# A change to a kernel

A Trainium2 kernel in raw Bass. Each change is traced through the code before it is run; then its result is given, and at the end why.

## The inputs

From the reference program:

~~~python
D_MODEL = 1024
BATCH = 1
SEQ = 1024
DEPTH = 1
DEC_BATCH = 1
DEC_SEQ = 32
PAST_LEN = 2048
CHUNK = 64
HEAD_DIM = 64
N_SB_HEADS = 8
N_SWA_HEADS = 8
N_SWA_KV_HEADS = 2
SWA_GROUP = N_SWA_HEADS // N_SWA_KV_HEADS
WINDOW = 128
N_BAND = WINDOW // CHUNK + 1
SB_BLOCK = 128
SB_WIDTH = N_SB_HEADS * HEAD_DIM
SWA_WIDTH = N_SWA_HEADS * HEAD_DIM
SWA_KV_WIDTH = N_SWA_KV_HEADS * HEAD_DIM
MIX_WIDTH = SB_WIDTH + SWA_WIDTH
IN_WIDTH = 3 * SB_WIDTH + SWA_WIDTH + 2 * SWA_KV_WIDTH
SPLITS = (SB_WIDTH, 2 * SB_WIDTH, 3 * SB_WIDTH, 3 * SB_WIDTH + SWA_WIDTH,
          3 * SB_WIDTH + SWA_WIDTH + SWA_KV_WIDTH)
N_KEYS = 128
N_EXPERTS = N_KEYS * N_KEYS
N_PEER_HEADS = 8
PEER_QUERY_DIM = 256
PEER_HALF = PEER_QUERY_DIM // 2
PEER_TOPK = 16
PEER_BLOCK = 128
RMS_EPS = 1e-6
kernel_name = 'stickbreak_swa_peer_streaming_step'
_drawn_inputs = setup_inputs
def setup_inputs(seed: int = 0) -> dict:
    key = jax.random.key(seed)
    ks = jax.random.split(key, 20)
    def nrm(k, shape, scale):
        return jax.random.normal(k, shape, jnp.float32) * scale
    return {
        'x_prompt': nrm(ks[0], (BATCH, SEQ, D_MODEL), 1.0),
        'x_sample': nrm(ks[1], (DEC_BATCH, DEC_SEQ, D_MODEL), 1.0),
        'cache_sb_k': nrm(ks[2], (DEPTH, DEC_BATCH, PAST_LEN, N_SB_HEADS, HEAD_DIM), 1.0),
        'cache_sb_v': nrm(ks[3], (DEPTH, DEC_BATCH, PAST_LEN, N_SB_HEADS, HEAD_DIM), 1.0),
        'cache_swa_k': nrm(ks[4], (DEPTH, DEC_BATCH, WINDOW, N_SWA_KV_HEADS, HEAD_DIM), 1.0),
        'cache_swa_v': nrm(ks[5], (DEPTH, DEC_BATCH, WINDOW, N_SWA_KV_HEADS, HEAD_DIM), 1.0),
        'norm_mix': 1.0 + nrm(ks[6], (DEPTH, D_MODEL), 0.1),
        'w_in': nrm(ks[7], (DEPTH, D_MODEL, IN_WIDTH), D_MODEL ** -0.5),
        'swa_sinks': nrm(ks[8], (DEPTH, N_SWA_HEADS), 1.0),
        'norm_sb_out': 1.0 + nrm(ks[9], (DEPTH, SB_WIDTH), 0.1),
        'norm_swa_out': 1.0 + nrm(ks[10], (DEPTH, SWA_WIDTH), 0.1),
        'w_out': nrm(ks[11], (DEPTH, MIX_WIDTH, D_MODEL), MIX_WIDTH ** -0.5),
        'norm_ffn': 1.0 + nrm(ks[12], (DEPTH, D_MODEL), 0.1),
        'w_peer_q': nrm(ks[13], (DEPTH, D_MODEL, N_PEER_HEADS * PEER_QUERY_DIM), D_MODEL ** -0.5),
        'peer_keys_1': nrm(ks[14], (DEPTH, N_KEYS, PEER_HALF), PEER_HALF ** -0.5),
        'peer_keys_2': nrm(ks[15], (DEPTH, N_KEYS, PEER_HALF), PEER_HALF ** -0.5),
        'peer_u': nrm(ks[16], (DEPTH, N_EXPERTS, D_MODEL), D_MODEL ** -0.5),
        'peer_v': nrm(ks[17], (DEPTH, N_EXPERTS, D_MODEL), 0.5),
        'norm_final': 1.0 + nrm(ks[18], (D_MODEL,), 0.1),
    }
def setup_inputs(seed=0):
    import zlib
    import numpy as np
    out = dict(_drawn_inputs(seed))
    spreads = {}
    factors = {}
    for name, (base, spread) in spreads.items():
        noise = np.random.default_rng([zlib.crc32(name.encode()), seed]).standard_normal(out[name].shape)
        drawn = base * np.exp(spread * noise) if base else spread * noise
        out[name] = __import__('jax').numpy.asarray(drawn.astype(out[name].dtype))
    for name, factor in factors.items():
        out[name] = (out[name] * factor).astype(out[name].dtype)
    return out
~~~

## The kernel

This version passes the check below. Parts that the changes do not touch are left out, as marked.

~~~python
from contextlib import ExitStack
import numpy as np
import concourse.bass as bass
from concourse import mybir
ALU = mybir.AluOpType
ACT = mybir.ActivationFunctionType
AXX = mybir.AxisListType.X
F32 = mybir.dt.float32
U32 = mybir.dt.uint32
P = 128
DM = 1024
DK = DM // P
SEQ = 1024
NT = SEQ // P
TS = 32
TOK = SEQ + TS
PAST = 2048
HD = 64
NH = 8
SBW = NH * HD
WIN = 128
CHUNK = 64
KVW = 2 * HD
INW = 3 * SBW + SBW + 2 * KVW
C_QSB, C_KV, C_QSW, C_KVSW, C_END = 0, 4, 12, 16, 18
NATW = 2 * SBW + 2 * KVW
PH = 8
TOPK = 16
NKEY = 128
QH = 128
EPS = 1e-6
SCALE = HD ** -0.5
MASKED = -1e30
FAR = 1e32
LOWEST = -3.0e38
RING = 7
COPIES = P // TS
PART = TOPK // COPIES
def constants():
    s = np.arange(P)
    suffix = (s[:, None] >= s[None, :]).astype(np.float32)
    before = (s[:, None] < s[None, :]).astype(np.float32)
    c = {
        "ident": np.eye(P, dtype=np.float32),
        "neg_suffix": -suffix,
        "neg_ones": -np.ones((P, P), np.float32),
        "visible": before,
        "hidden": ((1 - before) * np.float32(MASKED)).astype(np.float32),
        "iota": np.tile(np.concatenate([s[:TOPK] * TOPK, s[:TOPK]]).astype(np.float32), (P, 1)),
    }
    q, k = np.arange(P), np.arange(2 * P) - P
    lo = (q // CHUNK) * CHUNK - WIN
    seen = (k[None, :] >= lo[:, None]) & (k[None, :] < lo[:, None] + WIN + CHUNK)
    c["dist"] = np.where(seen, np.abs(q[:, None] - k[None, :]), FAR).astype(np.float32)
    qs, ks = np.arange(TS), np.arange(WIN + TS) - WIN
    c["dist_sample"] = np.abs(qs[:, None] - ks[None, :]).astype(np.float32)
    c["fold"] = np.tile(np.eye(TS, dtype=np.float32), (P // TS, 1))
    return c
def rsqrt_guess(nc, act, mean, work, out):
    nc.scalar.activation(work, mean, ACT.Ln)
    act.drain()
    return nc.scalar.activation(out, work, ACT.Exp, scale=-0.5)
def rsqrt_newton(nc, dve, mean, guess, work, out):
# ... lines 64 to 69 left out
    return nc.vector.tensor_tensor(out, work, guess, ALU.mult)
def hold(engine, sem, value):
    engine.wait_ge(sem, value)
    engine.nop(nofuse=True)
def projection_phase(nc, io, w_q, w_out, s_w_late):
    with ExitStack() as ctx:
        sb = lambda name, shape: ctx.enter_context(nc.sbuf_tensor(name, shape, F32))
        ps = lambda name, shape: ctx.enter_context(nc.psum_tensor(name, shape, F32))
        sem = lambda name: ctx.enter_context(nc.semaphore(name))
        ident = sb("p1_ident", [P, P])
# ... lines 80 to 83 left out
        xnT = sb("xnT", [P, DK, TOK])
# ... lines 85 to 130 left out
        def _(sp):
            sp.dma_start(ident[:], io["ident"]).then_inc(s_const, 16)
            sp.dma_start(g_mix[:], io["norm_mix"].rearrange("o (k p) -> p (o k)", p=P),
                         allow_slow_non_contiguous=True).then_inc(s_const, 16)
            for t in range(NT + 1):
                if t >= 4:
                    sp.wait_ge(s_xT, t - 3)
                rows, src = (P, io["x_prompt"][t * P:(t + 1) * P, :]) if t < NT else (TS, io["x_sample"])
                sp.dma_start(x_in[0:rows, t % 4, :], src).then_inc(s_x[t % 4], 16)
            def load_w(c, s):
                src = io["w_in"].rearrange("(k p) n -> p k n", p=P)[:, :, bass.ds(c * P, P)]
                sp.dma_start(w[:, s, :, :], src).then_inc(s_w[s], 16)
            load_w(0, 0)
            load_w(1, 1)
            for late, name, done in ((w_q, "w_peer_q", s_w_late[0]), (w_out, "w_out", s_w_late[1])):
                sp.dma_start(late[:], io[name].rearrange("(k p) n -> p k n", p=P)).then_inc(done, 16)
            with sp.Fori(0, C_END // 2 - 1) as pair:
                for s in range(2):
                    sp.wait_ge(s_mm, pair * 2 + (s + 1))
                    load_w(pair * 2 + (s + 2), s)
        @block.scalar
        def _(act):
            act.preload_act_table_set("natural_log_exp_and_others")
            def square(t, s, turn, rows):
                act.wait_ge(s_x[s], (turn + 1) * 16)
                nc.scalar.activation(squares[0:rows, s % 2, :], x_in[0:rows, s, :], ACT.Square,
                                     accum_out=stat[0:rows, s, 0:1]).then_inc(s_sq, 1)
                act.wait_ge(s_mean, t + 1)
                rsqrt_guess(nc, act, stat[0:rows, s, 1:2], stat[0:rows, s, 2:3],
                            stat[0:rows, s, 3:4]).then_inc(s_guess, 1)
            tiles(act, square)
            act.sem_inc(s_evA, 2)
            def evacuate(c, s, pair, kv, lo):
                act.wait_ge(s_mm, c + 1)
                act.wait_ge(s_st[s], pair * 16)
                act.wait_ge(s_tr, {C_QSB: 2, C_QSW: 10, C_KVSW: 10}[lo] if kv is None or lo == C_KVSW else kv + 1)
                scale = SCALE if kv is None else 1.0
                nc.scalar.activation(stage[:, s, 0:512], acc[s][:, 0:512], ACT.Copy, scale=scale)
                nc.scalar.activation(stage[:, s, SEQ:TOK], acc[s][:, 1024:1024 + TS], ACT.Copy,
                                     scale=scale).then_inc(s_evA, 1)
            columns(act, [evacuate])
        @block.vector
        def _(dve):
            dve.sem_inc(s_xnT, 2)
            dve.wait_ge(s_const, 32)
            def normalise(t, s, turn, rows):
                dve.wait_ge(s_sq, t + 1)
                nc.vector.tensor_scalar(stat[0:rows, s, 1:2], stat[0:rows, s, 0:1], 1.0 / DM, EPS,
                                        ALU.mult, ALU.add).then_inc(s_mean, 1)
                dve.wait_ge(s_guess, t + 1)
                rsqrt_newton(nc, dve, stat[0:rows, s, 1:2], stat[0:rows, s, 3:4], stat[0:rows, s, 4:5],
                             stat[0:rows, s, 5:6])
                dve.drain()
                nc.vector.tensor_scalar(x_in[0:rows, s, :], x_in[0:rows, s, :], stat[0:rows, s, 5:6],
                                        None, ALU.mult).then_inc(s_xs, 1)
            def scale_turned(t, s, rows):
                dve.wait_ge(s_xT, t + 1)
                out = xnT[:, :, bass.ds(t * P, P)] if rows == P else xnT[:, :, SEQ:TOK]
                src = acc[s % 2][:, 0:DM].rearrange("p (k t) -> p k t", k=DK)[:, :, 0:rows]
                nc.vector.tensor_tensor(out, src, g_mix[:].unsqueeze(2).broadcast_to([P, DK, rows]),
                                        ALU.mult).then_inc(s_xnT, 1)
            tiles(dve, normalise, scale_turned)
            dve.sem_inc(s_evD, 2)
            def evacuate(c, s, pair, kv, lo):
                dve.wait_ge(s_mm, c + 1)
                dve.wait_ge(s_st[s], pair * 16)
                dve.wait_ge(s_tr, {C_QSB: 2, C_QSW: 10, C_KVSW: 10}[lo] if kv is None or lo == C_KVSW else kv + 1)
                nc.vector.tensor_scalar(stage[:, s, 512:1024], acc[s][:, 512:1024],
                                        SCALE if kv is None else 1.0, None, ALU.mult).then_inc(s_evD, 1)
            def natural(c, s, pair, kv, lo):
                if kv is None:
                    return
                dve.wait_ge(s_tr, kv + 3)
                dve.wait_ge(s_ns[s], (pair - lo // 2) * 32 if lo == C_KV else (C_QSW - C_KV) // 2 * 32)
                nc.vector.tensor_copy(nat[:, s, 0:NT, :], turn[:].rearrange("p (t n) -> p t n", t=NT))
                nc.vector.tensor_copy(nat[0:TS, s, NT, :], acc[s][0:TS, 1152:1280]).then_inc(s_nat, 1)
            columns(dve, [evacuate, natural])
        @block.tensor
        def _(pe):
            pe.wait_ge(s_const, 32)
            def turn_x(t, s, turn, rows):
                pe.wait_ge(s_xs, t + 1)
                pe.wait_ge(s_xnT, t + 1)
                for k in range(DK):
                    last = nc.tensor.transpose(acc[s % 2][:, k * P:k * P + rows], x_in[0:rows, s, k * P:(k + 1) * P],
                                               ident[0:rows, 0:rows])
                last.then_inc(s_xT, 1)
            tiles(pe, turn_x)
            pe.sem_inc(s_tr, 2)
            pe.wait_ge(s_xnT, 2 + NT + 1)
            def project(c, s, pair, kv, lo):
                pe.wait_ge(s_w[s], (pair + 1) * 16)
                pe.wait_ge(s_evA, c + 1)
                pe.wait_ge(s_evD, c + 1)
                if kv is None or lo == C_KVSW:
                    if lo != C_QSB:
                        pe.wait_ge(s_nat, C_QSW - C_KV)
                elif s == 1:
                    pe.wait_ge(s_nat, kv - 1)
                for a, b in ((0, 512), (512, 1024), (SEQ, TOK)):
                    for k in range(DK):
                        last = nc.tensor.matmul(acc[s][:, a:b], w[:, s, k, :], xnT[:, k, a:b],
                                                start=(k == 0), stop=(k == DK - 1))
                last.then_inc(s_mm, 1)
            def turn_natural(c, s, pair, kv, lo):
                if kv is None:
                    return
                pe.wait_ge(s_evA, c + 3)
                pe.wait_ge(s_evD, c + 3)
                pe.wait_ge(s_nat, kv)
                for t in range(NT):
                    nc.tensor.transpose(turn[:, t * P:(t + 1) * P], stage[:, s, t * P:(t + 1) * P], ident[:])
                nc.tensor.transpose(acc[s][0:TS, 1152:1280], stage[:, s, SEQ:TOK], ident[:]).then_inc(s_tr, 1)
            columns(pe, [project, turn_natural])
        @block.gpsimd
        def _(pool):
            def store(c, s, pair, kv, lo):
                pool.wait_ge(s_evA, c + 3)
                pool.wait_ge(s_evD, c + 3)
                pool.dma_start(io["projT"][c, :, :], stage[:, s, :]).then_inc(s_st[s], 16)
            def store_natural(c, s, pair, kv, lo):
                if kv is None:
                    return
                pool.wait_ge(s_nat, kv + 1)
                col = bass.ds(kv * P, P)
                pool.dma_start(io["nat"][0:SEQ, col].rearrange("(t p) n -> p t n", p=P),
                               nat[:, s, 0:NT, :]).then_inc(s_ns[s], 16)
                pool.dma_start(io["nat"][SEQ:TOK, col], nat[0:TS, s, NT, :]).then_inc(s_ns[s], 16)
            columns(pool, [store, store_natural])
            for s in range(2):
                pool.wait_ge(s_st[s], C_END // 2 * 16)
                pool.wait_ge(s_ns[s], NATW // P // 2 * 32)
def blocks_of(t):
    return t + 1 if t < NT else 1 + PAST // P
def steps_of(t):
    return 2 * blocks_of(t) if t < NT else blocks_of(t)
STEP0 = [sum(steps_of(a) for a in range(t)) for t in range(NT + 2)]
def route_slot(t, head):
    return 4 * head - 22 if t == 0 else t * P - 54 + 9 * head
def tail_slot(t):
    return route_slot(t, 0) - 23
def window_slot(t, w):
    return tail_slot(t) - 20 + 4 * w
def step_slot(t, e):
    return window_slot(t, 0) - 2 - 4 * (steps_of(t) - e)
FIRST_SLOT = step_slot(0, 0) - 8
GATHERS = (NT + 1) * P - 3 * TS
LAST_SLOT = GATHERS + 24
STEP_AT = {step_slot(t, e): (t, e) for t in range(NT + 1) for e in range(steps_of(t))}
WINDOW_AT = {window_slot(t, w): (t, w) for t in range(NT + 1) for w in range(4)}
TAIL_AT = {tail_slot(t): t for t in range(NT + 1)}
ROUTE_AT = {route_slot(t, head): (t, head) for t in range(NT + 1) for head in range(PH)}
GROUP_AT = {(g + 1) * TS: g for g in range(GATHERS // TS)}
X_AT = {TS * (g - 1) + 2 * b if g else 2 * b - 18: (g, b) for g in range(GATHERS // TS) for b in range(2)}
FINISH_AT = {min((t + 1) * P, GATHERS): t for t in range(NT + 1)}
def fused_phase(nc, io, w_q, w_out, s_w):
    with ExitStack() as ctx:
        def sb(name, shape, dt=F32):
            return ctx.enter_context(nc.sbuf_tensor("f_" + name, shape, dt))
        ps = lambda name, shape: ctx.enter_context(nc.psum_tensor("f_" + name, shape, F32))
        sem = lambda name: ctx.enter_context(nc.semaphore("f_" + name))
        ident = sb("ident", [P, P])
        neg_suffix = sb("neg_suffix", [P, P])
        neg_ones = sb("neg_ones", [P, P])
        visible = sb("visible", [P, P])
        hidden = sb("hidden", [P, P])
        fold = sb("fold", [P, TS])
        iota = sb("iota", [P, 2, TOPK])
        sinks = sb("sinks", [P, NH])
        g_out = sb("g_out", [P, DK])
# ... lines 301 to 318 left out
        xnT = sb("xnT", [P, DK, P])
# ... lines 320 to 334 left out
        packed = sb("packed", [P, TOPK, 2])
        idx = sb("idx", [P, 2, PH, TOPK], U32)
        gates = sb("gates", [P, 2, PH, TOPK])
        uv = sb("uv", [P, RING, 2 * DM])
        x_rep = sb("x_rep", [P, 2, DM])
        hid = sb("hid", [P, 4, PART])
        act_hid = sb("act_hid", [P, 2, PART])
        gate_fold = sb("gate_fold", [P, 4, PART, TS])
        diag = sb("diag", [P, 2, PART, TS])
        y = sb("y", [P, DM])
        y_part = sb("y_part", [P, DM])
        y_stat = sb("y_stat", [P, 6])
        y_acc = ps("y_acc", [P, DM])
        z = ps("z", [P, DM])
        q_ps = ps("q_ps", [P, 512])
        sel_ps = ps("sel_ps", [P, 512])
        o_sb = ps("o_sb", [P, 512])
        o_sw = ps("o_sw", [P, 512])
# ... lines 353 to 356 left out
        S = {n: sem(n) for n in names}
        S_UV = [sem(f"uv{i}") for i in range(RING)]
        S_Q = [sem(f"q_pad{i}") for i in range(2)]
        S_K = [sem(f"kT{i}") for i in range(2)]
        S_V = [sem(f"v{i}") for i in range(2)]
        block = ctx.enter_context(nc.Block())
        def rows_of(t):
            return P if t < NT else TS
        def tokens_of(t):
            return slice(t * P, t * P + rows_of(t))
        def step(t, e):
            return (STEP0[t] + e, *(divmod(e, t + 1) if t < NT else (0, e)))
        def keys_of(t, b):
            return P if t < NT or b else TS
        def half_loads(t, e):
            if t < NT:
                return STEP0[t] // 2 + e // 2 + 1
            return STEP0[NT] // 2 + e + 1
        def first_key(t):
            return 0 if t else P
        def last_key(t):
            return 2 * P if t < NT else WIN + TS
        def window_blocks(t):
            return ((1, P),) if t == 0 else ((0, P), (1, rows_of(t)))
        def dv_loads(t):
            return 3 * t + 2
        def expert_of(n):
            g, s = divmod(n, TS)
            return (g, g // 4, g % 4, *divmod(s, PART))
        @block.sync
        def _(sync):
            for dst, src in ((ident, "ident"), (neg_suffix, "neg_suffix"), (neg_ones, "neg_ones"), (visible, "visible"),
# ... lines 389 to 392 left out
            for dst, g in ((g_out[:, 0:4], "norm_sb_out"), (g_out[:, 4:8], "norm_swa_out"), (g_ffn[:], "norm_ffn")):
                sync.dma_start(dst, io[g].rearrange("o (k p) -> p (o k)", p=P),
                               allow_slow_non_contiguous=True).then_inc(S["const"], 16)
            sync.dma_start(g_final[:], io["norm_final"].partition_broadcast(P)).then_inc(S["const"], 16)
            for f in range(2):
# ... lines 398 to 405 left out
            def load_step_q(t):
                for f in range(2):
                    if t:
                        hold(sync, S["zs"], 4 * t - 2 + 2 * f)
                    load_q(t, f, 2 * f)
            def load_window_q(t, f, steps):
                hold(sync, S["z"], STEP0[t] + steps)
                load_q(t, f, C_QSW + 2 * f)
# ... lines 414 to 470 left out
            def load_x(t):
                hold(sync, S["tm"], t + 1)
                src = io["x_prompt"][tokens_of(t), :] if t < NT else io["x_sample"]
                sync.dma_start(merged[0:rows_of(t), :], src).then_inc(S["x_in"], 16)
            def store_h(t):
                hold(sync, S["h"], t + 1)
                sync.dma_start(io["h"][tokens_of(t), :], merged[0:rows_of(t), :]).then_inc(S["h_out"], 16)
# ... lines 478 to 484 left out
            def store_y(t):
                hold(sync, S["y_out"], t + 1)
                dst = io["y_prompt"][0, tokens_of(t), :] if t < NT else io["y_sample"][0, :, :]
                sync.dma_start(dst, y_part[0:rows_of(t), :]).then_inc(S["y_stored"], 16)
# ... lines 489 to 500 left out
            for n in range(FIRST_SLOT, LAST_SLOT):
# ... lines 502 to 531 left out
                if 8 <= n < 8 + 2 * len(copies) and n % 2 == 0:
                    dst, src = copies[n // 2 - 4]
                    sync.dma_start(dst, src).then_inc(S["copies"], 16)
            sync.wait_ge(S["copies"], 160)
            sync.wait_ge(S["y_stored"], (NT + 1) * 16)
        @block.gpsimd
        def _(pool):
            nc.gpsimd.memset(q_pad[:], 0.0).then_inc(S["zeroed"], 1)
            hold(pool, S["const"], 14 * 16)
            def routed_by(tick):
                g, t, j, head, _ = expert_of(4 * tick)
                return t * PH + head + 1
            def spread_gates(tick):
                g, t, j, head, _ = expert_of(4 * tick)
                if tick >= 4:
                    pool.wait_ge(S["diag"], (tick - 3) * 2)
                full = [P, PART, TS]
                nc.gpsimd.tensor_tensor(gate_fold[:, tick % 4, :, :], fold[:].unsqueeze(1).broadcast_to(full),
                                        gates[:, t % 2, head, j * PART:(j + 1) * PART].unsqueeze(2).broadcast_to(full),
                                        ALU.mult).then_inc(S["gate_fold"], 1)
            hold(pool, S["routed"], 1)
            spread_gates(0)
            for n in range(GATHERS):
                g, t, j, head, rank = expert_of(n)
                if rank == 0:
                    hold(pool, S["routed"], t * PH + head + 1)
                if rank == 3 and n + 1 < GATHERS:
                    hold(pool, S["routed"], routed_by(n // 4 + 1))
                    spread_gates(n // 4 + 1)
                if n >= RING:
                    hold(pool, S["vmm"], n - RING + 1)
                k = j * PART + rank
                pool.indirect_dma_start(uv[:, n % RING, :], None, io["peer_uv"],
                                        bass.IndirectOffsetOnAxis(ap=idx[:, t % 2, head, k:k + 1], axis=0),
                                        ).then_inc(S_UV[n % RING], 16)
        @block.scalar
        def _(act):
            act.preload_act_table_set("natural_log_exp_and_others")
            act.wait_ge(S["keys_turn"], 1)
            nc.scalar.activation(keysT[:].rearrange("p f n -> p (f n)"), q_ps[:, 0:2 * NKEY],
                                 ACT.Copy).then_inc(S["keys_copied"], 1)
            table = ["log"]
            def log_table():
                if table[0] != "log":
                    act.preload_act_table_set("natural_log_exp_and_others")
                    table[0] = "log"
            def z_of(t, e):
                s, f, b = step(t, e)
                return z[0:keys_of(t, b), (e % 2) * 512:(e % 2) * 512 + (512 if t < NT else 256)]
# ... lines 581 to 629 left out
            def merged_guess(t):
                rows = rows_of(t)
                act.wait_ge(S["mean2"], t + 1)
                log_table()
                rsqrt_guess(nc, act, stat[0:rows, 1, :], stat[0:rows, 2, :], stat[0:rows, 3, :]).then_inc(S["guess2"], 1)
            def merged_scale(t):
                rows = rows_of(t)
                act.wait_ge(S["mB"], t + 1)
                nc.scalar.activation(merged[0:rows, 0:512], o_sb[0:rows, :], ACT.Copy,
                                     scale=stat[0:rows, 5, 0:1]).then_inc(S["mA"], 1)
            def h_square(t):
                rows = rows_of(t)
                act.wait_ge(S["h"], t + 1)
                nc.scalar.activation(xn[0:rows, :], merged[0:rows, :], ACT.Square,
                                     accum_out=stat[0:rows, 0, 0:1]).then_inc(S["ssh"], 1)
# ... lines 645 to 650 left out
            def xn_turned(t):
                act.wait_ge(S["tx"], t + 1)
                if t:
                    act.wait_ge(S["q"], t * PH)
                    act.wait_ge(S["x_mm"], 8 * t)
                for k in range(DK):
                    turned, out = z[:, k * P:k * P + rows_of(t)], xnT[:, k, :]
                    if t == NT:
                        turned = turned.unsqueeze(1).broadcast_to([P, COPIES, TS])
                        out = out.rearrange("p (c t) -> p c t", c=COPIES)
                    last = nc.scalar.activation(out, turned, ACT.Copy, scale=g_ffn[:, k:k + 1])
                last.then_inc(S["xTe"], 1)
            def copy_x(g, b):
                act.wait_ge(S["x_mm"], 2 * g + b + 1)
                if g >= 2:
                    act.wait_ge(S["dot"], (g - 1) * TS)
                nc.scalar.activation(x_rep[:, g % 2, b * 512:(b + 1) * 512], o_sw[:], ACT.Copy).then_inc(S["x_rep"], 1)
            def copy_q(r):
                act.wait_ge(S["q"], r + 1)
                if r:
                    act.wait_ge(S["qt"], r)
                nc.scalar.activation(q[:], q_ps[:, 0:2 * QH], ACT.Copy).then_inc(S["qe"], 1)
            def copy_qT(r):
                act.wait_ge(S["qt"], r + 1)
                if r:
                    act.wait_ge(S["scores"], r)
                nc.scalar.activation(qT[:].rearrange("p f t -> p (f t)"), q_ps[:, 0:2 * P], ACT.Copy).then_inc(S["qTe"], 1)
            def exp_gate(r):
                act.wait_ge(S["best"], r + 1)
                nc.scalar.activation(gate[:], best[:], ACT.Exp, bias=total[:, 0:1],
                                     accum_out=total[:, 1:2]).then_inc(S["gate_exp"], 1)
            def experts(batch):
                tick, first = batch // 2, batch % 2 * 2
                act.wait_ge(S["dot"], (batch + 1) * 2)
                table[0] = "gelu"
                nc.scalar.activation(act_hid[:, tick % 2, first:first + 2], hid[:, tick % 4, first:first + 2], ACT.Gelu)
                act.wait_ge(S["gate_fold"], tick + 1)
                if tick >= 2:
                    act.wait_ge(S["vmm"], (batch - 3) * 2)
                act.drain()
                for i in range(first, first + 2):
                    made = nc.scalar.activation(diag[:, tick % 2, i, :], gate_fold[:, tick % 4, i, :], ACT.Copy,
                                                scale=act_hid[:, tick % 2, i:i + 1])
                made.then_inc(S["diag"], 1)
            def group_out(g):
                act.wait_ge(S["vmm"], (g + 1) * TS)
                if g:
                    act.wait_ge(S["y_fold"], 2 * g)
                if g and g % 4 == 0:
                    act.wait_ge(S["y_stored"], g // 4 * 16)
                nc.scalar.activation(y_part[:], y_acc[:], ACT.Copy).then_inc(S["y_ev"], 1)
            def square(t):
                rows = rows_of(t)
                act.wait_ge(S["added"], 2 * min(4 * t + 4, GATHERS // TS))
                nc.scalar.activation(y_part[0:rows, :], y[0:rows, :], ACT.Square,
                                     accum_out=y_stat[0:rows, 0:1]).then_inc(S["squares"], 1)
            def guess(t):
                rows = rows_of(t)
                act.wait_ge(S["mean"], t + 1)
                log_table()
                rsqrt_guess(nc, act, y_stat[0:rows, 1:2], y_stat[0:rows, 2:3], y_stat[0:rows, 3:4]).then_inc(S["guess"], 1)
# ... lines 712 to 737 left out
        def _(dve):
            dve.wait_ge(S["const"], 14 * 16)
            def dot(n):
                g = n // TS
                tick = n // PART
                if n % TS == 0:
                    dve.wait_ge(S["x_rep"], 2 * g + 2)
                dve.wait_ge(S_UV[n % RING], (n // RING + 1) * 16)
                row_u = uv[:, n % RING, 0:DM]
                nc.vector.tensor_tensor_reduce(row_u, row_u, x_rep[:, g % 2, :], 1.0, 0.0, ALU.mult, ALU.add,
                                               hid[:, tick % 4, n % PART:n % PART + 1]).then_inc(S["dot"], 1)
            def keep(t, e):
                s, f, b = step(t, e)
                keys, width = keys_of(t, b), 512 if t < NT else 256
                if s:
                    dve.wait_ge(S["tri"], s)
                if b == 1 and t == NT:
                    nc.vector.memset(later[:, 0:width], 0.0)
                    dve.drain()
                    nc.vector.tensor_copy(later[0:TS, 0:width], sp[0:TS, 0:width])
                elif b == 1:
                    nc.vector.tensor_copy(later, sp)
                elif b:
                    nc.vector.tensor_tensor(later[:, 0:width], later[:, 0:width], sp[:, 0:width], ALU.add)
                if b:
                    dve.drain()
                if e == 0 and t:
                    dve.wait_ge(S["tx"], t)
                dve.wait_ge(S["ln"], s + 1)
                made = nc.vector.scalar_tensor_tensor(sp[0:keys, 0:width], z[0:keys, (e % 2) * 512:(e % 2) * 512 + width],
                                                      0.0, soft[0:keys, 0:width], ALU.max, ALU.add)
                if b == 0:
                    dve.drain()
                    n = rows_of(t)
                    view = sp[0:keys, 0:width].rearrange("p (h q) -> p h q", q=n)
                    made = nc.vector.tensor_tensor(view, view, visible[0:keys, 0:n].unsqueeze(1).broadcast_to(
                        [keys, width // n, n]), ALU.mult)
                made.then_inc(S["sp"], 1)
# ... lines 776 to 810 left out
            def merged_mean(t):
                rows = rows_of(t)
                dve.wait_ge(S["ssq"], t + 1)
                nc.vector.tensor_scalar(stat[0:rows, 1, :], stat[0:rows, 0, :], 1.0 / 512, EPS,
                                        ALU.mult, ALU.add).then_inc(S["mean2"], 1)
# ... lines 816 to 822 left out
            def merged_turned(t):
                rows = rows_of(t)
                dve.wait_ge(S["tm"], t + 1)
                nc.vector.tensor_tensor(mergedT[:, :, 0:rows], z[:].rearrange("p (k t) -> p k t", k=DK)[:, :, 0:rows],
                                        g_out[:].unsqueeze(2).broadcast_to([P, DK, rows]), ALU.mult).then_inc(S["mTe"], 1)
            def residual(t):
                rows = rows_of(t)
                dve.wait_ge(S["op"], t + 1)
                dve.wait_ge(S["x_in"], t * 16 + 16)
                nc.vector.tensor_tensor(merged[0:rows, :], z[0:rows, :], merged[0:rows, :], ALU.add).then_inc(S["h"], 1)
# ... lines 833 to 893 left out
            def pack(r):
# ... lines 895 to 901 left out
                nc.vector.scalar_tensor_tensor(packed[:, :, 0], chosen[:, 0, :], float(NKEY), chosen[:, 1, :],
                                               ALU.mult, ALU.add)
                nc.vector.tensor_scalar(packed[:, :, 1], gate[:], total[:, 2:3], None, ALU.mult).then_inc(S["packed"], 1)
            def spread(r):
                t, head = divmod(r, PH)
                n = TOPK if t < NT else PART
                dve.wait_ge(S["sel"], r + 1)
                if t >= 2:
                    dve.wait_ge(S["gate_fold"], (t - 1) * TS - PH + head + 1)
                of = sel_ps[:, 0:2 * n].rearrange("p (k two) -> p k two", two=2)
                nc.vector.tensor_copy(idx[:, t % 2, head, 0:n], of[:, :, 0])
                nc.vector.tensor_copy(gates[:, t % 2, head, 0:n], of[:, :, 1]).then_inc(S["routed"], 1)
            def add(g, b):
                rows = slice(g % 4 * TS, (g % 4 + 1) * TS)
                cols = slice(b * 512, (b + 1) * 512)
                dve.wait_ge(S["y_fold"], 2 * g + b + 1)
                dve.wait_ge(S["h_in"], (g // 4 + 1) * 16)
                nc.vector.tensor_tensor(y[rows, cols], sel_ps[rows, :], y[rows, cols], ALU.add).then_inc(S["added"], 1)
            def mean(t):
                rows = rows_of(t)
                dve.wait_ge(S["squares"], t + 1)
                nc.vector.tensor_scalar(y_stat[0:rows, 1:2], y_stat[0:rows, 0:1], 1.0 / DM, EPS,
                                        ALU.mult, ALU.add).then_inc(S["mean"], 1)
# ... lines 925 to 955 left out
        def _(pe):
# ... lines 957 to 1084 left out
                                               ident[0:rows, 0:rows])
                last.then_inc(S["tx"], 1)
            def copies_of_x(g, b, n):
                t = g // 4
                pe.wait_ge(S["xTe"], t + 1)
                pe.wait_ge(S["msw"], sum(slot < n for slot in TAIL_AT))
                if g or b:
                    pe.wait_ge(S["x_rep"], 2 * g + b)
                for k in range(4 * b, 4 * b + 4):
                    for c in range(COPIES):
                        last = nc.tensor.matmul(o_sw[c * TS:(c + 1) * TS, k % 4 * P:(k % 4 + 1) * P],
                                                xnT[:, k, g % 4 * TS:(g % 4 + 1) * TS], ident[:], start=True, stop=True,
                                                skip_group_check=True)
                last.then_inc(S["x_mm"], 1)
            def queries(r):
                t, head = divmod(r, PH)
                if head == 0:
                    pe.wait_ge(S["xTe"], t + 1)
                if r == 0:
                    pe.wait_ge(s_w[0], 16)
                if r:
                    pe.wait_ge(S["cut"], r)
                for k in range(DK):
                    last = nc.tensor.matmul(q_ps[:, 0:2 * QH], xnT[:, k, :], w_q[:, k, head * 2 * QH:(head + 1) * 2 * QH],
                                            start=(k == 0), stop=(k == DK - 1))
                last.then_inc(S["q"], 1)
            def turn_queries(r):
                pe.wait_ge(S["qe"], r + 1)
                for f in range(2):
                    last = nc.tensor.transpose(q_ps[:, f * P:(f + 1) * P], q[:, f * QH:(f + 1) * QH], ident[:])
                last.then_inc(S["qt"], 1)
            def key_scores(r):
# ... lines 1117 to 1120 left out
                last.then_inc(S["scores"], 1)
            def sel_free(n, routed):
                added = sum(slot + 4 + 4 * b < n for slot in GROUP_AT for b in range(2))
                if routed:
                    pe.wait_ge(S["routed"], routed)
                if added:
                    pe.wait_ge(S["added"], added)
            def select(r, n):
                t = r // PH
                pe.wait_ge(S["packed"], r + 1)
                sel_free(n, r)
                for j in range(4 if t < NT else 1):
                    for c in range(COPIES):
                        last = nc.tensor.matmul(sel_ps[c * TS:(c + 1) * TS, j * 8:(j + 1) * 8], ident[:, j * TS:(j + 1) * TS],
                                                packed[:, c * PART:(c + 1) * PART, :].rearrange("p k two -> p (k two)"),
                                                start=True, stop=True, skip_group_check=True)
                last.then_inc(S["sel"], 1)
            def fold_group(g, b, n):
                pe.wait_ge(S["y_ev"], g + 1)
                sel_free(n, sum(slot + 10 <= n for slot in ROUTE_AT))
                rows = slice(g % 4 * TS, (g % 4 + 1) * TS)
                nc.tensor.matmul(sel_ps[rows, :], fold[:], y_part[:, b * 512:(b + 1) * 512], start=True, stop=True,
                                 skip_group_check=True).then_inc(S["y_fold"], 1)
            def experts(batch):
                tick, first = batch // 2, batch % 2 * 2
                opens = tick % PH == 0
                pe.wait_ge(S["diag"], batch + 1)
                if opens and tick:
                    pe.wait_ge(S["y_ev"], tick // PH)
                for b in range(2):
                    for i in range(first, first + 2):
                        n = tick * PART + i
                        last = nc.tensor.matmul(y_acc[i * TS:(i + 1) * TS, b * 512:(b + 1) * 512], diag[:, tick % 2, i, :],
                                                uv[:, n % RING, DM + b * 512:DM + (b + 1) * 512],
                                                start=opens, stop=False, skip_group_check=True)
                        if b == 1:
                            last.then_inc(S["vmm"], 1)
            for n in range(FIRST_SLOT, LAST_SLOT):
                if n % 2 == 1 and 0 <= n - 3 < GATHERS:
# ... lines 1160 to 1188 left out
OUTPUTS = {
# ... lines 1190 to 1195 left out
SCRATCH = {
# ... lines 1197 to 1200 left out
INPUT_SHAPES = {
# ... lines 1202 to 1209 left out
    rows = [np.asarray(inputs[n]).reshape(NKEY * NKEY, DM) for n in ("peer_u", "peer_v")]
# ... lines 1211 to 1218 left out
def kernel(**inputs):
# ... lines 1220 to 1223 left out
    io = {n: nc.dram_tensor(n, a.shape, F32, kind="ExternalInput").ap() for n, a in arrays.items()}
    for n, shape in OUTPUTS.items():
        io[n] = nc.dram_tensor(f"out_{n}", shape, F32, kind="ExternalOutput").ap()
    for n, shape in SCRATCH.items():
        io[n] = nc.dram_tensor(f"scratch_{n}", shape, F32, kind="Internal").ap()
    with ExitStack() as ctx:
        w_q = ctx.enter_context(nc.sbuf_tensor("w_q", [P, DK, PH * 2 * QH], F32))
        w_out = ctx.enter_context(nc.sbuf_tensor("w_out_sb", [P, DK, DM], F32))
        s_w = [ctx.enter_context(nc.semaphore(n)) for n in ("w_q_loaded", "w_out_loaded")]
# ... lines 1233 to 1237 left out
~~~

## The check

Each version is built for the chip and then run in the instruction-level simulator with its race detector on. The run must end, and the outputs must be finite and agree with the reference within bounds. A version can fail by a data race, a semaphore race, a deadlock, NaN or inf, wrong values, a read of memory that it has not written, or a refusal by the build. The simulator fills memory that was never written with NaN and refuses most reads of bytes that still belong to an earlier tile. The race detector takes semaphore waits and drains, with what follows from them, as order. Queue order serves between TensorE's matmuls and transposes, except in the row-tile case below; on another engine it does not order a compute instruction's write after an earlier compute instruction's read, whatever the distance. It also counts as data races, when nothing orders them, two engines on one PSUM bank and 32-partition quadrant, reads included; two matmuls from different row tiles of one tiling mode into one bank and quadrant; and two Pool instructions in which different Q7 cores both read or both write the same 16 partitions, the cores being counted from each operand's start partition. A wait on an engine's compute instruction covers its earlier compute instructions. Most reads of SBUF or PSUM bytes last written under another tensor's name are refused, padding included.

## Change 1, to the kernel above

~~~diff
--- before.py
+++ after.py
@@ -34,8 +34,10 @@
 FAR = 1e32
 LOWEST = -3.0e38
 RING = 7
-COPIES = P // TS
+GT = 64
+COPIES = P // GT
 PART = TOPK // COPIES
+SAMPLE_COPIES = P // TS
 def constants():
     s = np.arange(P)
     suffix = (s[:, None] >= s[None, :]).astype(np.float32)
@@ -54,7 +56,7 @@
     c["dist"] = np.where(seen, np.abs(q[:, None] - k[None, :]), FAR).astype(np.float32)
     qs, ks = np.arange(TS), np.arange(WIN + TS) - WIN
     c["dist_sample"] = np.abs(qs[:, None] - ks[None, :]).astype(np.float32)
-    c["fold"] = np.tile(np.eye(TS, dtype=np.float32), (P // TS, 1))
+    c["fold"] = np.tile(np.eye(GT, dtype=np.float32), (P // GT, 1))
     return c
 def rsqrt_guess(nc, act, mean, work, out):
     nc.scalar.activation(work, mean, ACT.Ln)
@@ -266,7 +268,9 @@
     return 2 * blocks_of(t) if t < NT else blocks_of(t)
 STEP0 = [sum(steps_of(a) for a in range(t)) for t in range(NT + 2)]
 def route_slot(t, head):
-    return 4 * head - 22 if t == 0 else t * P - 54 + 9 * head
+    if t == 0:
+        return 8 * head - 22
+    return 82 + 12 * head if t == 1 else t * P - 70 + (15 if t < NT else 11) * head
 def tail_slot(t):
     return route_slot(t, 0) - 23
 def window_slot(t, w):
@@ -275,13 +279,14 @@
     return window_slot(t, 0) - 2 - 4 * (steps_of(t) - e)
 FIRST_SLOT = step_slot(0, 0) - 8
 GATHERS = (NT + 1) * P - 3 * TS
+NG = 2 * NT + 1
 LAST_SLOT = GATHERS + 24
 STEP_AT = {step_slot(t, e): (t, e) for t in range(NT + 1) for e in range(steps_of(t))}
 WINDOW_AT = {window_slot(t, w): (t, w) for t in range(NT + 1) for w in range(4)}
 TAIL_AT = {tail_slot(t): t for t in range(NT + 1)}
 ROUTE_AT = {route_slot(t, head): (t, head) for t in range(NT + 1) for head in range(PH)}
-GROUP_AT = {(g + 1) * TS: g for g in range(GATHERS // TS)}
-X_AT = {TS * (g - 1) + 2 * b if g else 2 * b - 18: (g, b) for g in range(GATHERS // TS) for b in range(2)}
+GROUP_AT = {min((g + 1) * GT, GATHERS): g for g in range(NG)}
+X_AT = {GT * (g - 1) + 40 * (g % 2 == 0) + 2 * b if g else 2 * b - 18: (g, b) for g in range(NG) for b in range(2)}
 FINISH_AT = {min((t + 1) * P, GATHERS): t for t in range(NT + 1)}
 def fused_phase(nc, io, w_q, w_out, s_w):
     with ExitStack() as ctx:
@@ -294,7 +299,7 @@
         neg_ones = sb("neg_ones", [P, P])
         visible = sb("visible", [P, P])
         hidden = sb("hidden", [P, P])
-        fold = sb("fold", [P, TS])
+        fold = sb("fold", [P, GT])
         iota = sb("iota", [P, 2, TOPK])
         sinks = sb("sinks", [P, NH])
         g_out = sb("g_out", [P, DK])
@@ -337,10 +342,10 @@
         gates = sb("gates", [P, 2, PH, TOPK])
         uv = sb("uv", [P, RING, 2 * DM])
         x_rep = sb("x_rep", [P, 2, DM])
-        hid = sb("hid", [P, 4, PART])
-        act_hid = sb("act_hid", [P, 2, PART])
-        gate_fold = sb("gate_fold", [P, 4, PART, TS])
-        diag = sb("diag", [P, 2, PART, TS])
+        hid = sb("hid", [P, 8, 2])
+        act_hid = sb("act_hid", [P, 4, 2])
+        gate_fold = sb("gate_fold", [P, 4, 2, GT])
+        diag = sb("diag", [P, 3, 2, GT])
         y = sb("y", [P, DM])
         y_part = sb("y_part", [P, DM])
         y_stat = sb("y_stat", [P, 6])
@@ -381,8 +386,8 @@
         def dv_loads(t):
             return 3 * t + 2
         def expert_of(n):
-            g, s = divmod(n, TS)
-            return (g, g // 4, g % 4, *divmod(s, PART))
+            g, s = divmod(n, GT)
+            return (g, g // 2, g % 2, *divmod(s, PART if g < NG - 1 else TOPK // SAMPLE_COPIES))
         @block.sync
         def _(sync):
             for dst, src in ((ident, "ident"), (neg_suffix, "neg_suffix"), (neg_ones, "neg_ones"), (visible, "visible"),
@@ -538,32 +543,28 @@
         def _(pool):
             nc.gpsimd.memset(q_pad[:], 0.0).then_inc(S["zeroed"], 1)
             hold(pool, S["const"], 14 * 16)
-            def routed_by(tick):
-                g, t, j, head, _ = expert_of(4 * tick)
-                return t * PH + head + 1
-            def spread_gates(tick):
-                g, t, j, head, _ = expert_of(4 * tick)
-                if tick >= 4:
-                    pool.wait_ge(S["diag"], (tick - 3) * 2)
-                full = [P, PART, TS]
-                nc.gpsimd.tensor_tensor(gate_fold[:, tick % 4, :, :], fold[:].unsqueeze(1).broadcast_to(full),
-                                        gates[:, t % 2, head, j * PART:(j + 1) * PART].unsqueeze(2).broadcast_to(full),
+            def spread_gates(batch):
+                g, t, j, head, rank = expert_of(2 * batch)
+                hold(pool, S["routed"], t * PH + head + 1)
+                if batch >= 4:
+                    pool.wait_ge(S["diag"], batch - 3)
+                full = [P, 2, GT]
+                k = j * PART + rank
+                nc.gpsimd.tensor_tensor(gate_fold[:, batch % 4, :, :], fold[:].unsqueeze(1).broadcast_to(full),
+                                        gates[:, t % 2, head, k:k + 2].unsqueeze(2).broadcast_to(full),
                                         ALU.mult).then_inc(S["gate_fold"], 1)
-            hold(pool, S["routed"], 1)
-            spread_gates(0)
             for n in range(GATHERS):
                 g, t, j, head, rank = expert_of(n)
                 if rank == 0:
                     hold(pool, S["routed"], t * PH + head + 1)
-                if rank == 3 and n + 1 < GATHERS:
-                    hold(pool, S["routed"], routed_by(n // 4 + 1))
-                    spread_gates(n // 4 + 1)
                 if n >= RING:
                     hold(pool, S["vmm"], n - RING + 1)
                 k = j * PART + rank
                 pool.indirect_dma_start(uv[:, n % RING, :], None, io["peer_uv"],
                                         bass.IndirectOffsetOnAxis(ap=idx[:, t % 2, head, k:k + 1], axis=0),
                                         ).then_inc(S_UV[n % RING], 16)
+                if n % 2 == 0:
+                    spread_gates(n // 2)
         @block.scalar
         def _(act):
             act.preload_act_table_set("natural_log_exp_and_others")
@@ -652,18 +653,18 @@
                 act.wait_ge(S["tx"], t + 1)
                 if t:
                     act.wait_ge(S["q"], t * PH)
-                    act.wait_ge(S["x_mm"], 8 * t)
+                    act.wait_ge(S["x_mm"], 4 * t)
                 for k in range(DK):
                     turned, out = z[:, k * P:k * P + rows_of(t)], xnT[:, k, :]
                     if t == NT:
-                        turned = turned.unsqueeze(1).broadcast_to([P, COPIES, TS])
-                        out = out.rearrange("p (c t) -> p c t", c=COPIES)
+                        turned = turned.unsqueeze(1).broadcast_to([P, SAMPLE_COPIES, TS])
+                        out = out.rearrange("p (c t) -> p c t", c=SAMPLE_COPIES)
                     last = nc.scalar.activation(out, turned, ACT.Copy, scale=g_ffn[:, k:k + 1])
                 last.then_inc(S["xTe"], 1)
             def copy_x(g, b):
                 act.wait_ge(S["x_mm"], 2 * g + b + 1)
                 if g >= 2:
-                    act.wait_ge(S["dot"], (g - 1) * TS)
+                    act.wait_ge(S["dot"], (g - 1) * GT)
                 nc.scalar.activation(x_rep[:, g % 2, b * 512:(b + 1) * 512], o_sw[:], ACT.Copy).then_inc(S["x_rep"], 1)
             def copy_q(r):
                 act.wait_ge(S["q"], r + 1)
@@ -680,28 +681,27 @@
                 nc.scalar.activation(gate[:], best[:], ACT.Exp, bias=total[:, 0:1],
                                      accum_out=total[:, 1:2]).then_inc(S["gate_exp"], 1)
             def experts(batch):
-                tick, first = batch // 2, batch % 2 * 2
                 act.wait_ge(S["dot"], (batch + 1) * 2)
                 table[0] = "gelu"
-                nc.scalar.activation(act_hid[:, tick % 2, first:first + 2], hid[:, tick % 4, first:first + 2], ACT.Gelu)
-                act.wait_ge(S["gate_fold"], tick + 1)
-                if tick >= 2:
-                    act.wait_ge(S["vmm"], (batch - 3) * 2)
+                nc.scalar.activation(act_hid[:, batch % 4, :], hid[:, batch % 8, :], ACT.Gelu)
+                act.wait_ge(S["gate_fold"], batch + 1)
+                if batch >= 3:
+                    act.wait_ge(S["vmm"], (batch - 2) * 2)
                 act.drain()
-                for i in range(first, first + 2):
-                    made = nc.scalar.activation(diag[:, tick % 2, i, :], gate_fold[:, tick % 4, i, :], ACT.Copy,
-                                                scale=act_hid[:, tick % 2, i:i + 1])
+                for i in range(2):
+                    made = nc.scalar.activation(diag[:, batch % 3, i, :], gate_fold[:, batch % 4, i, :], ACT.Copy,
+                                                scale=act_hid[:, batch % 4, i:i + 1])
                 made.then_inc(S["diag"], 1)
             def group_out(g):
-                act.wait_ge(S["vmm"], (g + 1) * TS)
+                act.wait_ge(S["vmm"], min((g + 1) * GT, GATHERS))
                 if g:
                     act.wait_ge(S["y_fold"], 2 * g)
-                if g and g % 4 == 0:
-                    act.wait_ge(S["y_stored"], g // 4 * 16)
+                if g and g % 2 == 0:
+                    act.wait_ge(S["y_stored"], g // 2 * 16)
                 nc.scalar.activation(y_part[:], y_acc[:], ACT.Copy).then_inc(S["y_ev"], 1)
             def square(t):
                 rows = rows_of(t)
-                act.wait_ge(S["added"], 2 * min(4 * t + 4, GATHERS // TS))
+                act.wait_ge(S["added"], 2 * min(2 * t + 2, NG))
                 nc.scalar.activation(y_part[0:rows, :], y[0:rows, :], ACT.Square,
                                      accum_out=y_stat[0:rows, 0:1]).then_inc(S["squares"], 1)
             def guess(t):
@@ -738,14 +738,13 @@
         def _(dve):
             dve.wait_ge(S["const"], 14 * 16)
             def dot(n):
-                g = n // TS
-                tick = n // PART
-                if n % TS == 0:
+                g = n // GT
+                if n % GT == 0:
                     dve.wait_ge(S["x_rep"], 2 * g + 2)
                 dve.wait_ge(S_UV[n % RING], (n // RING + 1) * 16)
                 row_u = uv[:, n % RING, 0:DM]
                 nc.vector.tensor_tensor_reduce(row_u, row_u, x_rep[:, g % 2, :], 1.0, 0.0, ALU.mult, ALU.add,
-                                               hid[:, tick % 4, n % PART:n % PART + 1]).then_inc(S["dot"], 1)
+                                               hid[:, n // 2 % 8, n % 2:n % 2 + 1]).then_inc(S["dot"], 1)
             def keep(t, e):
                 s, f, b = step(t, e)
                 keys, width = keys_of(t, b), 512 if t < NT else 256
@@ -904,18 +903,18 @@
                 nc.vector.tensor_scalar(packed[:, :, 1], gate[:], total[:, 2:3], None, ALU.mult).then_inc(S["packed"], 1)
             def spread(r):
                 t, head = divmod(r, PH)
-                n = TOPK if t < NT else PART
+                n = TOPK if t < NT else TOPK // SAMPLE_COPIES
                 dve.wait_ge(S["sel"], r + 1)
                 if t >= 2:
-                    dve.wait_ge(S["gate_fold"], (t - 1) * TS - PH + head + 1)
+                    dve.wait_ge(S["gate_fold"], (t - 1) * P // 2)
                 of = sel_ps[:, 0:2 * n].rearrange("p (k two) -> p k two", two=2)
                 nc.vector.tensor_copy(idx[:, t % 2, head, 0:n], of[:, :, 0])
                 nc.vector.tensor_copy(gates[:, t % 2, head, 0:n], of[:, :, 1]).then_inc(S["routed"], 1)
             def add(g, b):
-                rows = slice(g % 4 * TS, (g % 4 + 1) * TS)
+                rows = slice(g % 2 * GT, g % 2 * GT + (GT if g < NG - 1 else TS))
                 cols = slice(b * 512, (b + 1) * 512)
                 dve.wait_ge(S["y_fold"], 2 * g + b + 1)
-                dve.wait_ge(S["h_in"], (g // 4 + 1) * 16)
+                dve.wait_ge(S["h_in"], (g // 2 + 1) * 16)
                 nc.vector.tensor_tensor(y[rows, cols], sel_ps[rows, :], y[rows, cols], ALU.add).then_inc(S["added"], 1)
             def mean(t):
                 rows = rows_of(t)
@@ -1085,15 +1084,14 @@
                                                ident[0:rows, 0:rows])
                 last.then_inc(S["tx"], 1)
             def copies_of_x(g, b, n):
-                t = g // 4
-                pe.wait_ge(S["xTe"], t + 1)
+                pe.wait_ge(S["xTe"], g // 2 + 1)
                 pe.wait_ge(S["msw"], sum(slot < n for slot in TAIL_AT))
                 if g or b:
                     pe.wait_ge(S["x_rep"], 2 * g + b)
                 for k in range(4 * b, 4 * b + 4):
                     for c in range(COPIES):
-                        last = nc.tensor.matmul(o_sw[c * TS:(c + 1) * TS, k % 4 * P:(k % 4 + 1) * P],
-                                                xnT[:, k, g % 4 * TS:(g % 4 + 1) * TS], ident[:], start=True, stop=True,
+                        last = nc.tensor.matmul(o_sw[c * GT:(c + 1) * GT, k % 4 * P:(k % 4 + 1) * P],
+                                                xnT[:, k, g % 2 * GT:(g % 2 + 1) * GT], ident[:], start=True, stop=True,
                                                 skip_group_check=True)
                 last.then_inc(S["x_mm"], 1)
             def queries(r):
@@ -1129,28 +1127,33 @@
                 t = r // PH
                 pe.wait_ge(S["packed"], r + 1)
                 sel_free(n, r)
-                for j in range(4 if t < NT else 1):
-                    for c in range(COPIES):
-                        last = nc.tensor.matmul(sel_ps[c * TS:(c + 1) * TS, j * 8:(j + 1) * 8], ident[:, j * TS:(j + 1) * TS],
-                                                packed[:, c * PART:(c + 1) * PART, :].rearrange("p k two -> p (k two)"),
+                size, copies = (GT, COPIES) if t < NT else (TS, SAMPLE_COPIES)
+                ranks = TOPK // copies
+                for j in range(rows_of(t) // size):
+                    for c in range(copies):
+                        last = nc.tensor.matmul(sel_ps[c * size:(c + 1) * size, j * 2 * ranks:(j + 1) * 2 * ranks],
+                                                ident[:, j * size:(j + 1) * size],
+                                                packed[:, c * ranks:(c + 1) * ranks, :].rearrange("p k two -> p (k two)"),
                                                 start=True, stop=True, skip_group_check=True)
                 last.then_inc(S["sel"], 1)
             def fold_group(g, b, n):
                 pe.wait_ge(S["y_ev"], g + 1)
                 sel_free(n, sum(slot + 10 <= n for slot in ROUTE_AT))
-                rows = slice(g % 4 * TS, (g % 4 + 1) * TS)
-                nc.tensor.matmul(sel_ps[rows, :], fold[:], y_part[:, b * 512:(b + 1) * 512], start=True, stop=True,
-                                 skip_group_check=True).then_inc(S["y_fold"], 1)
+                size = GT if g < NG - 1 else TS
+                rows = slice(g % 2 * GT, g % 2 * GT + size)
+                for f in range(0, GT, size):
+                    last = nc.tensor.matmul(sel_ps[rows, :], fold[:, f:f + size], y_part[:, b * 512:(b + 1) * 512],
+                                            start=(f == 0), stop=(f + size == GT), skip_group_check=True)
+                last.then_inc(S["y_fold"], 1)
             def experts(batch):
-                tick, first = batch // 2, batch % 2 * 2
-                opens = tick % PH == 0
+                opens = 2 * batch % GT == 0
                 pe.wait_ge(S["diag"], batch + 1)
-                if opens and tick:
-                    pe.wait_ge(S["y_ev"], tick // PH)
+                if opens and batch:
+                    pe.wait_ge(S["y_ev"], 2 * batch // GT)
                 for b in range(2):
-                    for i in range(first, first + 2):
-                        n = tick * PART + i
-                        last = nc.tensor.matmul(y_acc[i * TS:(i + 1) * TS, b * 512:(b + 1) * 512], diag[:, tick % 2, i, :],
+                    for i in range(2):
+                        n = 2 * batch + i
+                        last = nc.tensor.matmul(y_acc[i * GT:(i + 1) * GT, b * 512:(b + 1) * 512], diag[:, batch % 3, i, :],
                                                 uv[:, n % RING, DM + b * 512:DM + (b + 1) * 512],
                                                 start=opens, stop=False, skip_group_check=True)
                         if b == 1:
~~~

### Trace

1. The hunks, in order.
- Constants: `GT = 64`, `COPIES` 4→2, `PART` 4→8, new `SAMPLE_COPIES` = 4; `fold` becomes [128,64].
- Slots: `route_slot`, `NG = 17`, `GROUP_AT`, `X_AT`.
- SBUF: `fold`, `hid`, `act_hid`, `gate_fold`, `diag`.
- `expert_of`: groups of 64 gathers, two per tile.
- Pool: `spread_gates` works per batch of two and moves after the even gather; `routed_by` goes.
- ACT: `xn_turned`, `copy_x`, `experts`, `group_out`, `square`.
- DVE: `dot`, `spread`, `add`.
- PE: `copies_of_x` (o_sw), `select` and `fold_group` (sel_ps), `experts` (y_acc).

2. Gather numbering. `GATHERS` = 1152 − 96 = 1056 = 16·64 + 32, so `NG` = 17 holds. n=0 gives g=0, t=0, head 0, rank 0. n=575 gives g=8, s=63, head 7, rank 7, t=4, j=0. n=1055 gives g=16, s=31 and divisor 4: head 7, rank 3, t=8. `(g+1)*GT` for g=16 would be 1088, but `group_out` and `GROUP_AT` use the minimum 1056. Closed.

3. Does `select` lay out what the gathers index? For a prompt tile, size is 64 and ranks 8: j=0,1 write columns 0:16 and 16:32, rows c·64 onward. `spread` reads 16 pairs, so k = j·8+rank, matching `k = j * PART + rank`. The sample has size 32, four copies and ranks 4, so columns 0:8 and n=4. Output starts are 0/64 or 0/32/64/96, with K=128. Every `start=True` matmul is a group alone, so clearing bits costs nothing.

4. The x copies. `xnT[:, k, g%2*64:...]` transposed through `ident` gives 64 tokens on rows 0–63 and 64–127. For the sample, `xn_turned` places four copies of 32 tokens, so columns 0:64 hold two copies, and two output copies give four. This matches the four copies of `packed`. One b covers four k of 128 columns, one bank.

5. Is the sample sum complete, since `fold` now has 64 columns? A sample row p = 32c+tok feeds output row p mod 64, so copies 0,2 land in rows 0–31 and 1,3 in 32–63 of each y_acc half. `fold_group` then runs f=0 with start and f=32 without, into the same rows 0:32 of one bank. The Trainium skill's PSUM page says that a matmul without `first_mm` adds where the bit is set, and f=0 has just set it. Both columns are included, and `add` takes `TS` rows. Prompt groups run f=0 once.

6. y_acc. Batch 0 of a group opens i=0 (quadrants 0,1) and i=1 (quadrants 2,3), in two banks. No zero region reaches the other i. Batch 512 opens g=16 and waits `y_ev` ≥ 16, which is groups 0–15. `vmm` rises only for b=1, twice per batch, after both b=0 matmuls. Sound.

7. Buffer reuse.
- `diag` has three slots: batch 3 waits vmm ≥ 2, batch 100 waits ≥ 196, batch 527 waits ≥ 1050. Each covers batch−3.
- `act_hid` has four slots, and ACT rewrites after its own read. Batch 100's Gelu follows batch 99's wait vmm ≥ 194 and its `act.drain()`, and PE reached 194 only after `diag` of batch 96. Ordered.
- `hid` has eight slots: dot(216) needs its gather, which waited vmm ≥ 210, past batch 100.
- `gate_fold` has four slots: Pool batch 100 waits diag ≥ 97, which covers batch 96.

8. Does Pool now wait in a circle? At n=14 it waits vmm ≥ 8, issues the gather, then spreads batch 7 with diag ≥ 4; eight consumed gathers already imply four diag batches. ACT batch 7 needs `gate_fold` ≥ 8, issued right there. Nothing later on Pool is needed first. The removed `routed_by` hold is replaced by the hold inside `spread_gates`.

9. idx and gates reuse. `spread` for t=2 waits gate_fold ≥ 64, so batches 0–63 have read their gates. But gather 127 is issued after that spread and reads `idx[:, 0, 7, 15]`. Is it uncovered? `route_slot(2,0)` = 186, and `dot(127)` waits gather 127's completion before then if dots run by slot. The DVE loop is left out, so that placement is not printed, but PE consumes batch n by slot n−3 (`if n % 2 == 1 and 0 <= n - 3 < GATHERS`), which leaves dozens of slots of margin. No failure follows from printed lines.

10. x slots. g=1 at 0,2; g=2 at 104,106; g=3 at 128,130; g=16 at 1000,1002. Tile 1's routing starts at 82, so its xnT precedes 104; tile 8's is at 954, before 1000. o_sw is also used by the window work: tile 1 has windows from 39 and its tail at 59; tiles t ≥ 2 have 15..35 modulo 128. The x slots 0,2,104,106 stay outside. `copy_x` waits dot ≥ (g−1)·64, which frees group g−2. `xn_turned` waits x_mm ≥ 4t, the two groups per tile.

11. Routing deadlines, taking the +10 of `fold_group` as the spread point. Tile 0: 8h−12 against gather 8h. Tile 1: 92+12h against 128+8h; h=7 gives 176 before 184. Tiles 2–7: 128t−60+15h against 128t+8h; h=7 gives +45 before +56. Tile 8: 1041 before 1052. All are met.

12. Routes now overlap the next tile's window and tail: `route_slot(2,7)` = 291, which is also `tail_slot(3)`. `queries` waits only `cut` within the routing chain, and xnT is guarded by q ≥ 8t. The window lines are left out, so a private hazard there cannot be judged.

13. sel_ps ties. Tile 2 head 0: 186+10 = 196, and the fold for GROUP slot 192 with b=0 is at 192+4 = 196. `sel_free` uses `slot + 4 + 4 * b < n` for adds and `slot + 10 <= n` for routes, complementary at a tie with select first. If the unseen loops take fold or add first, a cycle results; those bodies are left out.

14. ACT order at a group edge. `experts(first+3)` needs the new group's first vmm, which needs `y_ev`. That batch's dots are gathers +6 and +7, while the fold index is +4, so the evacuation belongs earlier. That leaves room.

15. y_part. `group_out(2t)` waits y_stored ≥ 16t, the store of tile t−1, and y_fold ≥ 2g. `square(8)` waits added ≥ 34 = 2·17. These agree.

16. Space: `diag` grows by 512 bytes and `fold` by 128; the others are equal. Small.

17. Weighing: printed data paths, counts and reuse waits all close. The riskiest new access is sel_ps shared at slot 196, closed by the complementary counts in `sel_free`; the residual risk is a deadlock from loop order in left-out lines. The forecast is a pass.

Verdict before the run: it passes the check (chance of passing: 73 in 100).

### Result

The version passed the check. It also gave the right result on a Trainium2 chip.

## Why change 1 passed

A near version deadlocked:

~~~text
DeadlockException: Deadlock detected!
simulate(): machine quiescent with 10 timeline(s) still parked — deadlock:
  Core 0: PE waits for ACT, ACT waits for PE.
  The program has branches, so an instruction said to be still to come may never run.
  Core 0: PE is stuck at I-23484 (EventSemaphore, just before kernel.py:1093): f_xTe (Sem159) is 1 and must be >= 2. ACT I-10324 (Activation, kernel.py:662) would add 1, but comes 59 instructions after I-10244, where ACT is stuck; 7 more instructions would add to it.
[cut]
~~~

From that version to this one:

~~~diff
--- before.py
+++ after.py
@@ -271,5 +271,5 @@
     if t == 0:
         return 8 * head - 22
-    return 82 + 12 * head if t == 1 else t * P - 70 + 15 * head
+    return 82 + 12 * head if t == 1 else t * P - 70 + (15 if t < NT else 11) * head
 def tail_slot(t):
     return route_slot(t, 0) - 23
@@ -287,5 +287,5 @@
 ROUTE_AT = {route_slot(t, head): (t, head) for t in range(NT + 1) for head in range(PH)}
 GROUP_AT = {min((g + 1) * GT, GATHERS): g for g in range(NG)}
-X_AT = {GT * (g - 1) + 2 * b if g else 2 * b - 18: (g, b) for g in range(NG) for b in range(2)}
+X_AT = {GT * (g - 1) + 40 * (g % 2 == 0) + 2 * b if g else 2 * b - 18: (g, b) for g in range(NG) for b in range(2)}
 FINISH_AT = {min((t + 1) * P, GATHERS): t for t in range(NT + 1)}
 def fused_phase(nc, io, w_q, w_out, s_w):
~~~

The place most likely to break was the first x copy of a tile against that tile's `xnT`. `copies_of_x` waits `S["xTe"]` for `g // 2 + 1`, and `xn_turned` raises it only after PE's `tx`. PE runs its queue in order, so the copy must stand after the PE work that leads to that turn.

In the near version g=2 stood at 64 · 1 = slot 64, 18 slots before `route_slot(1, 0)` = 82. The message fits: PE waits for `f_xTe` to go from 1 to 2, and the ACT instruction that adds it comes 59 instructions after the one where ACT is stuck, with ACT waiting for PE. Which ACT wait that is was cut; likely it is `copy_x`'s wait for `x_mm`, which the copy itself raises.

The `40 * (g % 2 == 0)` term puts g=2 at 104. For every even g=2t with t ≥ 1 the copy lands at 128t − 24: 22 slots after `route_slot` for t=1 and 46 after it for t ≥ 2. `queries` at head 0 already requires `xTe` ≥ t+1, so the copy asks for nothing new. The other hunk changes only tile 8, so it does not touch this stop at `f_xTe` = 1: it brings head 7's `select`, at +10, from 1069 down to 1041, before gather 1052. No run tests it alone. The rule, that an in-order queue must not wait on work behind it, follows from the code and the message. The chip run also gave the right result.

The trace in hindsight. Step 10 decided it: "Tile 1's routing starts at 82, so its xnT precedes 104" is the real ordering, and g=2 at 104 and g=16 at 1000 recount correctly.

Step 9 is false in "PE consumes batch n by slot n−3": the printed test `0 <= n - 3 < GATHERS` takes index n−3 at slot n, so an index comes three slots later.

Steps 9, 12, 13 and 14 rested partly on left-out loops. The passing run settles the doubts of steps 12, 13 and 14 about a cycle or hazard in this version; the deadlines of step 11 recount correctly.

To carry over. When a change regroups work on a hand-made slot schedule, compute for every tile the slot of each consumer against the slot where its semaphore's producer chain finishes, since an in-order queue that waits on work placed behind it deadlocks.
